# A change to a kernel

A Trainium2 kernel in raw Bass. Each change is traced through the code before it is run; then its result is given, and at the end why.

## The inputs

From the reference program:

~~~python
D_MODEL = 2048
BATCH = 1
SEQ = 256
DEPTH = 2
DEC_BATCH = 8
DEC_SEQ = 1
PAST_LEN = 2048
PAGE_SIZE = 128
N_EVEN = (DEPTH + 1) // 2
N_ODD = DEPTH // 2
N_HEADS = 16
HEAD_DIM = 96
KV_HEADS = 4
HPG = N_HEADS // KV_HEADS
ATT_W = N_HEADS * HEAD_DIM
KVW = 2 * KV_HEADS * HEAD_DIM
CMP_BLOCK = 32
SEL_BLOCK = 64
SEL_RATIO = SEL_BLOCK // CMP_BLOCK
TOP_K = 16
WINDOW = 512
SEL_QBLK = 32
WIN_QBLK = 128
ROPE_THETA = 10000.0
SCALE = HEAD_DIM ** -0.5
FORCE = 1e9
NEG = -1e30
CONV_CH = D_MODEL // 4
CONV_W = 31
POOL_CH = D_MODEL // 4
POOL_WINDOWS = (2, 4, 8, 16)
POOL_GROUPS = len(POOL_WINDOWS)
POOL_GC = POOL_CH // POOL_GROUPS
POOL_STATE = max(POOL_WINDOWS) - 1
SGU_CH = D_MODEL - POOL_CH
SGU_GROUPS = 4
SGU_GC = SGU_CH // SGU_GROUPS
CHUNK = 128
D_FF = 4 * D_MODEL
ALPHA = (2 * DEPTH) ** 0.25
BETA = (8 * DEPTH) ** -0.25
LN_EPS = 1e-5
EVEN_IN = ATT_W + 3 * KVW + 3 * N_HEADS + 2 * CONV_CH
EVEN_CAT = ATT_W + CONV_CH
ODD_IN = POOL_CH + 2 * SGU_CH
~~~

The reference program's inputs, by name, type and shape:

~~~text
x_prompt: float32 [1, 256, 2048]
x_sample: float32 [8, 1, 2048]
cache_cmp_kv: float32 [1, 160, 128, 2, 4, 96]
cache_sel_kv: float32 [1, 160, 128, 2, 4, 96]
cache_win_kv: float32 [1, 8, 512, 2, 4, 96]
state_conv: float32 [1, 8, 30, 512]
state_pool: float32 [1, 8, 15, 512]
page_table: int32 [8, 16]
w_in_even: float32 [1, 2048, 4912]
w_out_even: float32 [1, 2048, 2048]
cmp_pe_k: float32 [1, 32, 96]
cmp_pe_v: float32 [1, 32, 96]
cmp_w_k: float32 [1, 96, 96]
cmp_w_v: float32 [1, 96, 96]
conv_w: float32 [1, 31, 512]
conv_b: float32 [1, 512]
conv_ln_g: float32 [1, 512]
conv_ln_b: float32 [1, 512]
w_in_odd: float32 [1, 2048, 3584]
w_out_odd: float32 [1, 2048, 2048]
pool_w: float32 [1, 4, 128, 128]
pool_scale: float32 [1, 512]
sgu_ln_g: float32 [1, 1536]
sgu_ln_b: float32 [1, 1536]
sgu_w: float32 [1, 4, 128, 128]
sgu_b: float32 [1, 4, 128]
mlp_w1: float32 [2, 2048, 8192]
mlp_w2: float32 [2, 8192, 2048]
ln_mix_g: float32 [2, 2048]
ln_mix_b: float32 [2, 2048]
ln_ffn_g: float32 [2, 2048]
ln_ffn_b: float32 [2, 2048]
~~~

## The kernel

This version passes the check below. Parts that the changes do not touch are left out, as marked.

~~~python
import numpy as np
import concourse.bass as bass
from concourse import mybir
from concourse.alu_op_type import AluOpType as ALU
from contextlib import ExitStack
from collections import namedtuple
from itertools import islice
F32 = mybir.dt.float32
F32R = mybir.dt.float32r
I32 = mybir.dt.int32
ACT = mybir.ActivationFunctionType
AX = mybir.AxisListType
D = 2048
SEQ = 256
# ... lines 15 to 17 left out
HEADS, HD, KVH = 16, 96, 4
HPG = HEADS // KVH
ATT = HEADS * HD
KVW = 2 * KVH * HD
KW = KVH * HD
PAGES = 16
NCB = 64
CONV_W = 31
# ... lines 26 to 46 left out
pg0 pg1 pg2 pg3 ptab_in page_ready page_reduced pg_evac sum_mm sum_copied tok_pair tok_copied ts_ready ts_copied
gate_tr gate_copied conv_in rows_mm rows_copied rope_done kv_rot q_tr q_split qz_done cmp_mm cmp_p cmp_gs pick_done imp_read lift_done pc_tr pc_copied
# ... lines 49 to 55 stand in the diff
win_out odd_in pool_in vtr vcopied vn_done wst_done mix_mm mix_ev pool_d pool_mm sgs_tr
std_in std_out padded kv_out stored x_out dve_step act_step""".split()
Semaphores = namedtuple("Semaphores", SEMS)
def build(nc, io):
    with ExitStack() as ctx:
        base = nc.sbuf_base + (-nc.sbuf_base) % 32
        room = (nc.sbuf_usable_end - base) // 128 * 128 - 128
        ctx.enter_context(nc.sbuf_tensor("whole_buffer", [128, room // 4], F32))
# ... lines 64 to 74 left out
        new = Region(0, room)
# ... lines 76 to 78 left out
        stage = new("stage", [128, 4, NT])
# ... lines 80 to 102 left out
        tok = a("tok", [128, 2, ATT + 3 * KVW])
# ... lines 104 to 127 left out
        uext = late("uext", [128, 4, SEQ + CONV_W - 1])
# ... lines 129 to 148 left out
        ckp = b("ckp", [HD, 32])
        ovr = b("ovr", [128, HD])
        ocf = b("ocf", [128, HD])
# ... lines 152 to 157 left out
        kmore = nc.alloc_sbuf_tensor_at("kmore", [128, 2, 4 * KW], F32, offset=base + a.at["tsam"])
        c2 = Region(region_c, region_b)
        qpt = c2("qpt", [HD, 2, 8, 128])
        otok0 = c2("otok0", [128, ATT])
        pp0 = c2("pp0", [128, 512])
        ktp = c2("ktp", [HD, 2, 2, SEQ])
        ptp = c2("ptp", [128, 2, 512])
        otok1 = c2("otok1", [128, ATT])
# ... lines 166 to 173 stand in the diff
        VALUE0 = 40
        def place(u):
# ... lines 176 to 208 left out
        psa = ctx.enter_context(nc.psum_tensor("psa", [128, 4, 512], F32))
        psm = ctx.enter_context(nc.psum_tensor("psm", [128, 4, 512], F32))
# ... lines 211 to 217 left out
        def Pm(name, lo=0, hi=None, parts=128):
            return param[0:parts, POFF[name] + lo:POFF[name] + (PARAM[name] if hi is None else hi)]
        ident = C("ident")
        ones = C("ones")
        Q0, KC0, KS0, KWN0 = 0, ATT, ATT + KVW, ATT + 2 * KVW
# ... lines 223 to 232 left out
        def _(sp):
# ... lines 234 to 280 left out
            for u in range(40):
# ... lines 282 to 286 left out
                to, at = slot(VALUE0 + u), kin[place(VALUE0 + u)]
# ... lines 288 to 311 left out
        def _(pool):
# ... lines 313 to 330 left out
            for u in range(8, 40):
# ... lines 332 to 336 left out
                for q in (2, 3):
                    at = PAGES * request(u) + 4 * (u // 8 - 1) + q
# ... lines 339 to 341 left out
            for u in range(8, 40):
                pool.wait_ge(s.v_used, before(VALUE0 + u) - VALUE0 + 1)
                for q in (2, 3):
                    at = PAGES * ((u - 8) // 4) + 4 * (u % 4) + q
# ... lines 346 to 377 left out
        def _(pe):
# ... lines 379 to 470 left out
            def gates():
# ... lines 472 to 475 left out
                mm(psm[0:32, 0, 96:144], hg[0:48, 4, NT - 32:NT], ident[0:48, 0:48], start=True, stop=True).then_inc(s.gate_tr, 1)
            def sample_rows():
# ... lines 478 to 480 left out
                def place(g, f, col, h, off):
                    d = 0
                    while d < HD:
                        tile, c = divmod(f + d, 128)
                        n, w = tile % 4, min(128 - c, HD - d)
                        at = one_hot(g, h)
# ... lines 487 to 500 left out
                for h in range(HPG):
                    for g in (0, 2, 1, 3):
                        at = one_hot(g, h)
# ... lines 504 to 507 left out
            def last_hooks(p, n):
# ... lines 509 to 516 left out
                if p == 3 and n == 3:
                    pe.wait_ge(s.rows_copied, 1)
                    nc.tensor.transpose(psm[0:HD, 0, 256:384], rows[:, 0, :], ident).then_inc(s.q_tr, 1)
            group(8, xhi, xlo, None, last_hooks)
            def query_hooks(p, n):
# ... lines 522 to 533 left out
                if p == 1:
                    pe.wait_ge(s.qz_done, 1)
                    pe.wait_ge(s.sum_copied, 8)
                    for r in range(NB):
                        for g in range(KVH):
# ... lines 539 to 542 left out
                if p == 3:
                    pe.wait_ge(s.lift_done, 1)
                    pe.wait_ge(s.rows_copied, 1)
# ... lines 546 to 561 stand in the diff
                            pe.wait_ge(kin[place(u)], landed(u))
                            if u >= 8:
                                pe.wait_ge(kin_p[place(u)], landed_p(u))
                        key = slot(u).rearrange("p (q t n) -> p q t n", q=4, t=3)
                        ins = mm(psa[32 * n:32 * n + 32, c % 2, :], qzr[:, t, e, 32 * n:32 * n + 32], key[:, :, t, :],
                                 start=(e == 0 and t == 0), stop=(e == 1 and t == 2), skip_group_check=True)
                        if t == 2:
                            ins.then_inc(s.k_used, 1)
            def turn_keys(c):
                pe.wait_ge(s.k_copied, c + 1)
                mm(psa[:, c % 2, :], C("perm"), ktmp[:], start=True, stop=True).then_inc(s.k_turned, 1)
            def values(u):
# ... lines 574 to 579 left out
                if u == 0:
                    pe.wait_ge(s.ocmp_copied, 1)
                    pe.wait_ge(s.t_cp, swin_event + 1)
# ... lines 583 to 586 left out
                if u >= 8 and r == 0:
                    pe.wait_ge(s.t_cp, sel_event + c + 1)
# ... lines 589 to 599 left out
            def flip_bank():
                if flips["n"] >= 2:
                    pe.wait_ge(s.t_cp, flips["n"] - 1)
                return psm[:, flips["n"] % 2, :]
            def flipped(last):
                last.then_inc(s.t_mm, 1)
                flips["n"] += 1
            def flip_queries(g, t, src):
                out = flip_bank()
                for h in range(HPG):
                    last = nc.tensor.transpose(out[0:HD, 128 * h:128 * h + 128], src[:, h * HD:(h + 1) * HD], ident)
                flipped(last)
            def plain_queries(g):
                for t in range(2):
                    flip_queries(g, t, tok[:, t, Q0 + g * KW:Q0 + (g + 1) * KW])
            def turned_queries(g):
                pe.wait_ge(s.q_rot, g + 1)
                for t in range(2):
                    flip_queries(g, t, tok[:, t, Q0 + g * KW:Q0 + (g + 1) * KW])
            def prompt_keys(g):
                out = flip_bank()
                for kind, off in enumerate((KS0, KWN0)):
                    for t in range(2):
# ... lines 623 to 638 stand in the diff
                for r in range(NB):
                    for g in range(KVH):
                        lo = 32 * strip_of(g, r)
                        last = mm(psm[lo:lo + 32, 3, 0:HD], qz[:, r, lo:lo + 32], psumv[:, r, g * HD:(g + 1) * HD],
                                  start=(r == 0), stop=(r == NB - 1))
                last.then_inc(s.ov_mm, 1)
            def compressed_turn():
                pe.wait_ge(s.ov_copied, 1)
                nc.tensor.transpose(psm[0:HD, 3, 128:256], ovr[:], ident).then_inc(s.ov_tr, 1)
            def compressed_output():
                pe.wait_ge(s.ov_turned, 1)
# ... lines 650 to 662 stand in the diff
            mm(psm[0:HD, 2, 0:32], Pm("wck", parts=HD), sump[:], start=True, stop=True)
            for g in range(KVH):
# ... lines 665 to 687 stand in the diff
                last = nc.tensor.transpose(out[:, 128 * i:128 * i + 128],
                                           pc[:, i].rearrange("p m n -> p (m n)"), ident)
# ... lines 690 to 696 stand in the diff
                for t in range(2):
# ... lines 698 to 705 stand in the diff
                    pe.wait_ge(s.t_cp, query_event)
# ... lines 707 to 711 left out
                for h in range(nh):
                    last = mm(psa[:, 2 + i % 2, w * h:w * h + w], qpt[:, g % 2, 4 * t + h0 + h, :], ktp[:, g % 2, kind, 0:w],
# ... lines 714 to 721 left out
            def outputs(i, event):
                g, kind, t, h0, nh = part(i)
                pe.wait_ge(s.t_cp, event + 1)
# ... lines 725 to 732 left out
            def turn_pair(m, bank, done):
                pe.wait_ge(s.otok_done, done)
                for k in range(2):
                    for t in range(2):
                        c = 128 * (2 * m + k)
                        last = nc.tensor.transpose(bank[:, 256 * k + 128 * t:256 * k + 128 * t + 128], otok[t][:, c:c + 128], ident)
                last.then_inc(s.cat_tr, 1)
            def keep_busy(n):
                pe.wait_ge(s.s_read, 24)
                for _ in range(n):
                    mm(psa[:, 3, 0:128], ident, ident, start=True, stop=True)
            query_event = flips["n"]
            events = {}
# ... lines 746 to 757 stand in the diff
                if i % 6 == 3 and i < 18:
                    prompt_keys(i // 6 + 1)
                if i % 6 == 4 and i < 18:
                    turned_queries(i // 6 + 1)
                    query_event = flips["n"]
                if i == 2:
                    pe.wait_ge(s.win_exp, 1)
                    swin_event = flips["n"]
                    out = flip_bank()
# ... lines 767 to 773 stand in the diff
                        out = flip_bank()
                        for n in range(4):
# ... lines 776 to 793 stand in the diff
                    turn_pair(0, psm[:, 3, :], 1)
                if i == 20:
                    pe.wait_ge(s.conv_y, 5)
                    turn_pair(1, psa[:, 0, :], 1)
# ... lines 798 to 809 left out
            pe.wait_ge(s.t_cp, flips["n"])
# ... lines 811 to 845 left out
            def norm():
# ... lines 847 to 856 left out
                for n in range(4):
                    mm(psa[:, n, 0:NT], ones[0:1, :], mean[0:1, :], start=False, stop=True).then_inc(s.z_cent, 1)
# ... lines 859 to 944 left out
        def _(act):
# ... lines 946 to 976 left out
            def stage_group(G, nt=4, out=True):
                for n in range(nt):
# ... lines 979 to 982 left out
                    A(stage[:, n, :], psa[:, n, 0:NT], ACT.Copy).then_inc(s.bank_free, 1)
# ... lines 984 to 989 left out
            def ts_copy(j):
                act.wait_ge(s.ts_ready, j)
                A(tsam[:, bass.ds(j - 1, 1), :], psm[:, 1, 0:128].rearrange("p (a n) -> p a n", a=1), ACT.Copy).then_inc(s.ts_copied, 1)
# ... lines 993 to 1019 left out
            A(hg[0:48, 4, :], psa[0:48, 2, 0:NT], ACT.Sigmoid).then_inc(s.bank_free, 1)
            def glu_a(n, bank, G):
                act.wait_ge(s.bank_done, 4 * G + bank + 1)
                A(uext[:, n, CONV_W - 1:], psa[:, bank, 0:SEQ], ACT.Copy).then_inc(s.act_step, 1)
# ... lines 1024 to 1032 left out
            A(tg[:], psm[0:32, 0, 96:144], ACT.Copy).then_inc(s.gate_copied, 1)
            A(gt[:].rearrange("p t n -> p (t n)"), psm[:, 0, 0:96], ACT.Copy).then_inc(s.gate_copied, 1)
# ... lines 1035 to 1037 left out
            A(rows[:, 0, :], psm[:, 2, 0:HD], ACT.Copy).then_inc(s.act_step, 1)
            A(sg[:, 0:3], psm[:, 0, 144:147], ACT.Copy).then_inc(s.act_step, 1)
            A(rows[:, 1:6, :].rearrange("p a d -> p (a d)"), psm[:, 2, 0:480], ACT.Copy).then_inc(s.rows_copied, 1)
# ... lines 1041 to 1043 left out
            A(hg[:, 0, :], psa[:, 3, 0:NT], ACT.Sigmoid).then_inc(s.bank_free, 1)
            act.wait_ge(s.q_tr, 1)
            A(qtr[:], psm[0:HD, 0, 256:384], ACT.Copy).then_inc(s.qt_copied, 1)
# ... lines 1047 to 1049 left out
            for n in range(3):
                act.wait_ge(s.bank_done, 37 + n + (n == 2))
                A(hg[:, 1 + n, :], psa[:, n, 0:NT], ACT.Sigmoid).then_inc(s.bank_free, 1 if n < 2 else 2)
            act.wait_ge(s.pc_tr, 1)
            pflat = qz[:].rearrange("p a b -> p (a b)")
            A(bass.AP(pflat.tensor, pflat.offset, [list(pflat.ap[0]), [32, KVH], [132, NB], [1, 4]]),
              psm[:, 2, 0:128].rearrange("p (g a b) -> p g a b", g=KVH, b=4), ACT.Copy).then_inc(s.pc_copied, 1)
            act.wait_ge(s.pk_mm, 1)
            A(sump[:], psm[0:HD, 3, 0:32], ACT.Copy).then_inc(s.act_step, 1)
# ... lines 1059 to 1063 left out
            def flip_copy(dst, parts=128, cols=512):
                n = flips["n"]
                act.wait_ge(s.t_mm, n + 1)
                A(dst, psm[0:parts, n % 2, 0:cols], ACT.Copy).then_inc(s.t_cp, 1)
                flips["n"] += 1
            def queries_copy(g):
                for t in range(2):
                    flip_copy(qpt[:, g % 2, 4 * t:4 * t + 4, :].rearrange("p i n -> p (i n)"), HD)
            def keys_copy(g):
                if g >= 2:
                    act.wait_ge(s.s_mm, 6 * (g - 1))
                flip_copy(ktp[:, g % 2].rearrange("p k n -> p (k n)"), HD)
            def rows_copy(c):
                act.wait_ge(s.k_used, 8 * c + 8)
                if c:
                    act.wait_ge(s.k_turned, c)
                A(ktmp[:], psa[:, c % 2, :], ACT.Copy).then_inc(s.k_copied, 1)
# ... lines 1081 to 1112 stand in the diff
                    flip_copy(ptp[:, (i - 1) % 2, :])
                if i % 6 == 3 and i < 18:
                    keys_copy(i // 6 + 1)
                if i % 6 == 4 and i < 18:
                    g = i // 6 + 1
                    if g == 1:
                        act.wait_ge(s.sc_mm, 4)
# ... lines 1120 to 1124 left out
                if i < 24:
# ... lines 1126 to 1128 left out
                    for h in range(nh):
                        c = 4 * (i % 4) + h
                        ins = A(pp[i % 2][:, w * h:w * h + w], pp[i % 2][:, w * h:w * h + w], ACT.Exp, bias=stp[:, c:c + 1],
# ... lines 1132 to 1134 left out
                    ins.then_inc(s.p_exp, 1)
                if i == 1:
# ... lines 1137 to 1160 stand in the diff
            act.wait_ge(s.v_used, 40)
            act.wait_ge(s.conv_z, 4)
            A(xhi[:, 12:16, 0:NT], stage[:], ACT.Copy).then_inc(s.cat_hi, 1)
# ... lines 1164 to 1167 left out
            A(xhi[:, 0:12, SEQ:NT].rearrange("p (g k) n -> p k g n", k=3),
              psm[:, 1, 0:96].rearrange("p (k g n) -> p k g n", k=3, g=4), ACT.Copy).then_inc(s.cat_hi, 1)
# ... lines 1170 to 1172 left out
            def residual(i, src, scale):
                act.wait_ge(s.x_in, 32)
                A(yacc[:, 4 * i:4 * i + 4, :], src[:, 4 * i:4 * i + 4, :], ACT.Copy, scale=scale).then_inc(s.y_init, 1)
# ... lines 1176 to 1189 left out
            def fold(L):
                G2 = (G_MLP0, G_OIN, G_MLP1)[L] - 2
                G3, Gn = G2 + 1, G2 + 2
                def high(k0):
                    act.wait_ge(s.z_cent, 4 * L + 4)
                    for k in range(k0, k0 + 4):
                        A(xhi[:, k, 0:NT], yacc[:, k, :], ACT.Identity, scale=gain(L, k)).then_inc(s.z_hi, 1)
                later(G2)
                A(xhi[:, :, NT:NT + 2], Pm("ln", 32 * L, 32 * L + 32).rearrange("p (a k) -> p k a", a=2), ACT.Copy).then_inc(s.z_edge, 1)
# ... lines 1199 to 1223 left out
            def whole(L, i, dst, done):
                act.wait_ge(s.z_norm, 4 * L + i + 1)
                if done is not s.x_fin:
                    for k in range(4 * i, 4 * i + 4):
                        A(x[:, k, :], yacc[:, k, :], ACT.Identity, scale=gain(L, k),
                          bias=Pm("ln", 32 * L + 16 + k, 32 * L + 17 + k)).then_inc(s.act_step, 1)
                for k in range(4 * i, 4 * i + 4):
                    ins = A(dst[:, k, :], yacc[:, k, :], ACT.Identity, scale=alph[:, 32 * L + k:32 * L + k + 1],
                            bias=alph[:, 32 * L + 16 + k:32 * L + 17 + k])
# ... lines 1233 to 1236 left out
            def norm(G):
# ... lines 1238 to 1247 left out
                for k0, m in CHUNKS[:-1]:
                    for k in range(k0, k0 + m):
                        act.wait_ge(s.ln_norm, k0 + m)
                        A(x[:, k, :], yacc[:, k, :], ACT.Identity, scale=gain(3, k),
                          bias=Pm("ln", 96 + 16 + k, 96 + 17 + k)).then_inc(s.ln_x, 1)
# ... lines 1253 to 1260 left out
            def normal_high(L, i):
                act.wait_ge(s.y_init, 4 + 4 * L + i + 1)
                A(nhi[:, 4 * i:4 * i + 4, :], x[:, 4 * i:4 * i + 4, :], ACT.Copy).then_inc(s.z_hi, 1)
# ... lines 1264 to 1288 left out
            def mlp(G0, L, hb):
                def products(f, lo, hi):
                    with act.Fori(lo, hi) as g:
                        later(G0 + f * 8 + g)
                        split(G0 + f * 8 + g + 1, 0)
                        split(G0 + f * 8 + g + 1, 1)
# ... lines 1295 to 1384 left out
        def _(dve):
# ... lines 1386 to 1392 left out
            def step(ins):
                steps["n"] += 1
                ins.then_inc(s.dve_step, 1)
                dve.wait_ge(s.dve_step, steps["n"])
# ... lines 1397 to 1499 left out
            V.tensor_tensor(qsplit[:], bc(rows[:, 1:2, :], 128, KVH, HD),
                            bc(C("own").rearrange("p (g a) -> p g a", a=1), 128, KVH, HD), ALU.mult).then_inc(s.q_split, 1)
            split(9, 1)
            def spread(q, n):
                zflat = q[0:HD].rearrange("p a b -> p (a b)")
                dst = bass.AP(zflat.tensor, zflat.offset, [list(zflat.ap[0]), [32, KVH], [132, NB], [1, 4]])
                V.tensor_copy(dst, psm[0:HD, 0, 128 * n:128 * n + 128].rearrange("p (g a b) -> p g a b", g=KVH, b=4)).then_inc(s.qz_done, 1)
# ... lines 1507 to 1536 left out
            V.reduce_sum(imp[:], psm[:, 1, 0:NCB].rearrange("p (a b) -> p a b", b=2), AX.X).then_inc(s.imp_read, 1)
            dve.wait_ge(s.imp_read, 1)
# ... lines 1539 to 1547 left out
            def query_rope(g):
                dve.wait_ge(s.t_mm, 2 * g + 2)
                if g:
                    dve.wait_ge(s.q_rot, g)
                q = tok[:, :, Q0 + g * KW:Q0 + (g + 1) * KW].rearrange("p t (h d) -> p t h d", d=HD)
                t1 = qtmp[:, 0].rearrange("p (t h d) -> p t h d", t=2, h=HPG)
                t2 = qtmp[:, 1].rearrange("p (t h d) -> p t h d", t=2, h=HPG)
                V.tensor_tensor(t1, q[:, :, :, 0:48], angles("sinp"), ALU.mult)
                step(V.tensor_tensor(t2, q[:, :, :, 48:96], angles("sinp"), ALU.mult))
                V.tensor_tensor(q[:, :, :, 0:48], q[:, :, :, 0:48], angles("cosp"), ALU.mult)
                step(V.tensor_tensor(q[:, :, :, 48:96], q[:, :, :, 48:96], angles("cosp"), ALU.mult))
                V.tensor_tensor(q[:, :, :, 0:48], q[:, :, :, 0:48], t2, ALU.subtract)
                V.tensor_tensor(q[:, :, :, 48:96], q[:, :, :, 48:96], t1, ALU.add).then_inc(s.q_rot, 1)
            dve.wait_ge(s.pk_mm, 1)
# ... lines 1562 to 1571 left out
            for n in range(4):
                V.tensor_tensor(uext[:, n, CONV_W - 1:], uext[:, n, CONV_W - 1:], hg[:, n, 0:SEQ], ALU.mult).then_inc(s.glu_done, 1)
                V.tensor_tensor(usx[:, n, :, CONV_W - 1], unew[:, n, :], hg[:, n, SEQ:NT], ALU.mult).then_inc(s.glu_done, 1)
            dve.wait_ge(s.glu_done, 8)
            for n in range(4):
                step(V.tensor_tensor(rt[:].rearrange("p (b w) -> p b w", w=CONV_W), usx[:, n, :, :],
                                     bc(Pm("cw", n * CONV_W, (n + 1) * CONV_W).rearrange("p (a w) -> p a w", a=1), 128, NB, CONV_W),
# ... lines 1579 to 1597 stand in the diff
                    V.tensor_scalar(swin[:], psa[:, 0, :], SCALE, None, ALU.mult).then_inc(s.k_evac, 1)
                    dve.wait_ge(s.k_evac, 1)
                    step(V.reduce_max(st[:, 8:9], swin[:], AX.X))
                    step(V.tensor_tensor(st[:, 9:10], st[:, 8:9], st[:, 2:3], ALU.max))
                    V.tensor_scalar(st[:, 10:11], st[:, 9:10], -1.0, None, ALU.mult)
                    V.tensor_scalar(st[:, 3:4], st[:, 2:3], st[:, 9:10], None, ALU.subtract).then_inc(s.win_ready, 1)
                    return
                n = c - 1
                V.scalar_tensor_tensor(srow[:, 512 * n:512 * n + 512].rearrange("p (a b) -> p a b", b=64),
                                       psa[:, c % 2, :].rearrange("p (a b) -> p a b", b=64), SCALE,
                                       bc(selm[:, 8 * n:8 * n + 8].rearrange("p (a b) -> p a b", b=1), 128, 8, 64),
                                       ALU.mult, ALU.add).then_inc(s.k_evac, 1)
                dve.wait_ge(s.k_evac, c + 1)
                step(V.reduce_max(st[:, 24 + n:25 + n], srow[:, 512 * n:512 * n + 512 + (n == 3)], AX.X))
                if n == 3:
                    step(V.reduce_max(st[:, 29:30], st[:, 24:28], AX.X))
                    V.tensor_scalar(st[:, 28:29], st[:, 29:30], -1.0, None, ALU.mult).then_inc(s.sel_ready, 1)
            dve.wait_ge(s.pk_copied2, 1)
            V.tensor_tensor(cvblk[:].rearrange("p (h d) -> p h d", d=HD),
# ... lines 1617 to 1624 stand in the diff
                                             bc(C("cmpadd", 8 * t, 8 * t + 8).rearrange("p (a n) -> p a n", a=1), 128, 16, 8),
# ... lines 1626 to 1629 left out
            step(V.reduce_max(stp[:, 32:64], pc8, AX.X))
# ... lines 1631 to 1638 stand in the diff
                                      bc(C("cmpmul", 8 * t, 8 * t + 8).rearrange("p (a n) -> p a n", a=1), 128, 16, 8), ALU.mult)
# ... lines 1640 to 1642 left out
            step(V.reduce_sum(fc, pc8, AX.X))
# ... lines 1644 to 1652 stand in the diff
                    o = 2 * g + t
                    dve.wait_ge(s.pv_mm, o + 1)
                    V.tensor_tensor(otok[t][:, g * KW:(g + 1) * KW].rearrange("p (h d) -> p h d", d=HD),
# ... lines 1656 to 1662 stand in the diff
                dve.wait_ge(s.s_mm, i + 1)
# ... lines 1664 to 1666 left out
                V.scalar_tensor_tensor(v, psa[:, 2 + i % 2, :].rearrange("p (h n) -> p h n", h=nh), SCALE,
# ... lines 1668 to 1672 left out
            def weights_event(i):
                n = 12 + i
                n += 1 if i >= 2 else 0
# ... lines 1676 to 1682 stand in the diff
                f = stp[:, c:c + nh]
                dve.wait_ge(s.p_exp, i + 1)
# ... lines 1685 to 1701 left out
            def own_rows(ph):
                dve.wait_ge(s.dve_step, steps["n"])
                dve.wait_ge(s.v_used, (4, 8, 24, 40)[ph])
                src = psm[:, 3, 0:KW] if ph % 2 == 0 else psa[:, 1, 0:KW]
                f = bc(st[:, 32 + 4 * ph:36 + 4 * ph].rearrange("p (r a) -> p r a", a=1), 128, 4, HD)
                V.tensor_tensor(otmp[:].rearrange("p (r d) -> p r d", d=HD), src.rearrange("p (r d) -> p r d", d=HD),
                                f, ALU.mult).then_inc(s.o_half, 1)
                dve.wait_ge(s.o_half, ph + 1)
                to = orow[:] if ph == 0 else rt[:, 0:HD]
                step(V.tensor_reduce(to, otmp[:].rearrange("p (r d) -> p d r", d=HD), AX.X, ALU.add))
                if ph == 3:
                    V.tensor_tensor(orow[:], orow[:], rt[:, 0:HD], ALU.add).then_inc(s.o_row, 1)
                elif ph:
                    step(V.tensor_tensor(orow[:], orow[:], rt[:, 0:HD], ALU.add))
# ... lines 1716 to 1721 left out
            def pair_low(m, bank, high, done, n):
                dve.wait_ge(s.cat_hi, high)
# ... lines 1724 to 1733 stand in the diff
                    collect(i - 2)
                if i == 12:
                    dve.wait_ge(s.ocmp_copied, 1)
                    for src, f in ((ocf[:], sg[:, 0:1]), (rows[:, 4, :], st[:, 12:13]), (rows[:, 5, :], st[:, 11:12])):
# ... lines 1738 to 1774 stand in the diff
                    own_rows(2)
                if i in (20, 21, 22):
                    pair_low(i - 20, psa[:, 0, :] if i == 21 else psm[:, 3, :], i - 19, s.cat_src, 1)
# ... lines 1778 to 1780 left out
            V.tensor_tensor(xlo[:, 0:12, SEQ:NT].rearrange("p (g k) n -> p k g n", k=3),
                            psm[:, 1, 0:96].rearrange("p (k g n) -> p k g n", k=3, g=4),
                            xhi[:, 0:12, SEQ:NT].rearrange("p (g k) n -> p k g n", k=3).bitcast(F32), ALU.subtract).then_inc(s.x_ready, 4)
# ... lines 1784 to 1786 left out
            V.tensor_tensor(xlo[:, 12:16, 0:NT], stage[:], xhi[:, 12:16, 0:NT].bitcast(F32), ALU.subtract).then_inc(s.x_ready, 4)
            split(G_EOUT, 1)
            def add_group(G, g):
                for n in range(4):
                    dve.wait_ge(s.bank_done, 4 * G + n + 1)
                    y = yacc[:, bass.ds(4 * g + n, 1), :]
                    V.tensor_tensor(y, psa[:, n:n + 1, 0:NT], y, ALU.add).then_inc(s.bank_free, 1)
# ... lines 1794 to 1807 left out
            def fold(G0, L, y):
# ... lines 1809 to 1853 left out
                for n in range(4):
                    dve.wait_ge(s.bank_done, 4 * G3 + n + 1)
                    V.tensor_tensor(yacc[:, 12 + n, :], psa[:, n, 0:NT], yacc[:, 12 + n, :], ALU.add).then_inc(s.bank_free, 1)
# ... lines 1857 to 1989 left out
            def mlp(G0, L, hb, y):
# ... lines 1991 to 1999 left out
                def products(f, lo=0):
                    with dve.Fori(lo, 4) as g:
                        product(G0 + f * 8 + g + 4, g)
# ... lines 2003 to 2240 left out
    ins = dict(
        w=np.concatenate(groups, 0),
        x=tokens.T.reshape(KT, 128, NT).transpose(1, 0, 2).reshape(128, KT * NT),
        const=const, tri=tri, param=par,
        pe=np.tile(np.concatenate([v["cmp_pe_k"][0], v["cmp_pe_v"][0]], 1), (4, 1)),
        ptab=v["page_table"].reshape(1, NB * PAGES),
# ... lines 2247 to 2259 left out
    ins = {k: np.ascontiguousarray(a) for k, a in ins.items()}
# ... lines 2261 to 2286 left out
~~~

## The check

Each version is built for the chip and then run in the instruction-level simulator with its race detector on. The run must end, and the outputs must be finite and agree with the reference within bounds. A version can fail by a data race, a semaphore race, a deadlock, NaN or inf, wrong values, a read of memory that it has not written, or a refusal by the build. The simulator fills memory that was never written with NaN and refuses most reads of bytes that still belong to an earlier tile.

## Change 1, to the kernel above

~~~diff
--- before.py
+++ after.py
@@ -49,7 +49,7 @@
 qt_copied ov_mm ov_copied ov_tr ov_turned ocmp_mm ocmp_copied tri_in k0 k1 k2 k3 k4 k5 k6 k_used k_copied k_turned k_evac win_ready win_exp sel_ready sel_exp
 kq0 kq1 kq2 kq3 kq4 kq5 kq6 v_used o_half o_row
 ln_norm ln_x z_sum z_mean z_cent z_sq z_hi z_edge z_part z_tot z_norm x_fin gb_done ev_done od_done y_init
-glu_done conv_sum conv_mean conv_sq conv_var conv_sig conv_y conv_z
+glu_done conv_sum conv_mean conv_sq conv_var conv_sig conv_y conv_z conv_prod conv_add
 pk_prod pk_mm pk_copied pk_mm2 pk_copied2 cv_blk sc_mm sc_read gexp gcexp gp_done q_rot
 t_mm t_cp s_mm s_read s_max p_exp pv_mm o_read
 cat_src cat_hi cat_tr otok_done relu_done sq_done hh_done hid_ready
@@ -166,8 +166,14 @@
         pp1 = c2("pp1", [128, 512])
         otok, pp = (otok0, otok1), (pp0, pp1)
         ocs = hg[0:HD, 4, 0:128]
+        prod = nc.alloc_sbuf_tensor_at("prod", [128, 3, 4, SEQ], F32, offset=base + new.at["x"])
         psums = nc.alloc_sbuf_tensor_at("psums", [128, KW], F32, offset=base + a.at["hg"] + NT * 4)
         stp = hg[:, 4, 136:264]
+        KEYS_AT = {1: 7, 3: 8, 5: 9}
+        SEL_AT = 8
+        SUMS = (2, 2, 1, 1, 1, 1, 1, 1, 2, 2, 1, 2, 2, 2, 1)
+        def value_slots(i):
+            return (2, 1) if i in (6, 9, 12, 15) else (1, 1) if 6 <= i < 24 else (0, 0)
         def part(i):
             g, kind, sub = i // 6, i // 3 % 2, i % 3
             return g, kind, min(sub, 1), (0, 0, 2)[sub], (4, 2, 2)[sub]
@@ -546,16 +552,16 @@
                     mm(psm[:, 1, 0:NCB], C("gsum"), plift[:], start=True, stop=True).then_inc(s.cmp_gs, 1)
                     nc.tensor.transpose(psm[:, 2, 0:128], pcx[:], ident).then_inc(s.pc_tr, 1)
             group(9, xhi, xlo, None, query_hooks)
-            def keys(j):
+            def keys(j, rounds=(0, 1, 2)):
                 c, e = divmod(j, 2)
                 if j == 0:
                     pe.wait_ge(s.qz_done, 2)
-                if e == 0:
+                if e == 0 and rounds[0] == 0:
                     if c < 2:
                         pe.wait_ge(s.bank_free, 4 * (G_EOUT - 1) + c + 1)
                     else:
                         pe.wait_ge(s.k_evac, c - 1)
-                for t in range(3):
+                for t in rounds:
                     for n in range(4):
                         u = 4 * j + n
                         if t == 0:
@@ -623,16 +629,28 @@
                         last = nc.tensor.transpose(out[0:HD, 256 * kind + 128 * t:256 * kind + 128 * t + 128],
                                                    tok[:, t, off + g * HD:off + (g + 1) * HD], ident)
                 flipped(last)
+            def block_score(g, i):
+                c = 128 * (i // 4) + 32 * g + 8 * (i % 4)
+                return mm(psa[:, 3, c:c + 8], qpt[:, g % 2, i, :], ckp[:, 8 * g:8 * g + 8], start=True, stop=True)
             def block_scores(g):
                 pe.wait_ge(s.t_cp, 2 * g + 2)
-                if g == 0:
+                for i in range(8):
+                    last = block_score(g, i)
+                last.then_inc(s.sc_mm, 1)
+            def queries_and_blocks(g):
+                pe.wait_ge(s.t_cp, 2 * g)
+                if g == 1:
                     pe.wait_ge(s.pk_copied2, 1)
                     pe.wait_ge(s.bank_free, 4 * G_EOUT)
-                for i in range(8):
-                    c = 128 * (i // 4) + 32 * g + 8 * (i % 4)
-                    last = mm(psa[:, 3, c:c + 8], qpt[:, g % 2, i, :], ckp[:, 8 * g:8 * g + 8],
-                              start=True, stop=True)
-                last.then_inc(s.sc_mm, 1)
+                for t in range(2):
+                    out = flip_bank()
+                    for h in range(HPG):
+                        scored = block_score(g - 1, 4 * t + h)
+                        q = Q0 + g * KW + h * HD
+                        last = nc.tensor.transpose(out[0:HD, 128 * h:128 * h + 128], tok[:, t, q:q + HD], ident)
+                    flipped(last)
+                    if t:
+                        scored.then_inc(s.sc_mm, 1)
             def compressed_sums():
                 pe.wait_ge(s.pk_copied, 1)
                 pe.wait_ge(s.pc_copied, 1)
@@ -650,13 +668,14 @@
                 mm(psm[:, 3, 256:256 + HD], ocs, Pm("wcv", parts=HD), start=True, stop=True).then_inc(s.ocmp_mm, 1)
             keys(0)
             pe.wait_ge(s.pk_prod, 1)
+            pe.wait_ge(s.imp_read, 1)
             for t in range(2):
                 for i in range(8):
                     last = mm(psm[0:HD, 3, i * 8 + 4 * t:i * 8 + 4 * t + 4], cprod[:, t, i * HD:(i + 1) * HD], C("blkz", 28, 32),
                               start=True, stop=True)
-            last.then_inc(s.pk_mm, 1)
-            pe.wait_ge(s.imp_read, 1)
-            plain_queries(0)
+                if t:
+                    last.then_inc(s.pk_mm, 1)
+                flip_queries(0, t, tok[:, t, Q0:Q0 + KW])
             keys(1)
             pe.wait_ge(s.pk_copied, 1)
             pe.wait_ge(s.pc_copied, 1)
@@ -665,23 +684,22 @@
                 last = mm(psm[32 * g:32 * g + 32, 2, 64:64 + HD], sumr[:, g, :], Pm("wcv", parts=HD),
                           start=True, stop=True)
             last.then_inc(s.pk_mm2, 1)
-            for g in range(KVH):
-                if g < 3:
-                    plain_queries(g + 1)
-                block_scores(g)
-                if g == 1:
-                    keys(2)
-                    turn_keys(0)
+            queries_and_blocks(1)
+            turn_keys(0)
+            keys(2)
+            queries_and_blocks(2)
+            compressed_sums()
+            queries_and_blocks(3)
             keys(3)
-            compressed_sums()
+            block_scores(3)
+            compressed_turn()
+            turned_queries(0)
+            turn_keys(1)
+            compressed_output()
             keys(4)
-            compressed_turn()
-            turn_keys(1)
-            turned_queries(0)
-            compressed_output()
-            keys(5)
             pe.wait_ge(s.kv_rot, 2)
             prompt_keys(0)
+            keys(5)
             pe.wait_ge(s.gp_done, 1)
             out = flip_bank()
             for i in range(2):
@@ -690,7 +708,6 @@
             block_event = flips["n"]
             flipped(last)
             turn_keys(2)
-            keys(6)
             pe.wait_ge(s.t_cp, block_event + 1)
             pe.wait_ge(s.cv_blk, 1)
             for g in range(KVH):
@@ -698,8 +715,8 @@
                     if g or t:
                         pe.wait_ge(s.o_read, 2 * g + t)
                     mm(psm[:, 2, 0:KW], pct[32 * g:32 * g + 32, t, :], cvblk[32 * g:32 * g + 32, :], start=True, stop=True).then_inc(s.pv_mm, 1)
-                if g == 1:
-                    keys(7)
+                    if 2 <= 2 * g + t < 5:
+                        keys(6, (2 * g + t - 2,))
             def scores(i):
                 g, kind, t, h0, nh = part(i)
                 if i % 6 == 0:
@@ -746,12 +763,12 @@
             for i in range(26):
                 if i < 24:
                     scores(i)
-                if i in (0, 2):
-                    keys(8 + i // 2)
-                if i in (1, 3):
-                    turn_keys(3 + i // 2)
-                if 4 <= i < 24:
+                if i in KEYS_AT:
+                    keys(KEYS_AT[i])
+                for _ in range(value_slots(i)[0]):
                     values(next(value_units))
+                if i in (2, 6):
+                    turn_keys(3 + i // 6)
                 if 1 <= i <= 24:
                     events[i - 1] = flips["n"]
                     flip_weights(i - 1)
@@ -767,7 +784,7 @@
                     for n in range(4):
                         last = nc.tensor.transpose(out[:, 128 * n:128 * n + 128], swin[:, 128 * n:128 * n + 128], ident)
                     flipped(last)
-                if i == 6:
+                if i == SEL_AT:
                     sel_event = flips["n"]
                     for c in range(4):
                         pe.wait_ge(s.sel_exp, c + 1)
@@ -776,18 +793,18 @@
                             last = nc.tensor.transpose(out[:, 128 * n:128 * n + 128],
                                                        srow[:, 512 * c + 128 * n:512 * c + 128 * n + 128], ident)
                         flipped(last)
-                if i == 13:
+                if i == 15:
                     pe.wait_ge(s.conv_sum, 1)
                     pe.wait_ge(s.k_evac, 5)
                     for n in range(4):
                         last = mm(psa[:, 0, 0:NT], ones, stage[:, n, :], start=(n == 0), stop=(n == 3))
                     last.then_inc(s.conv_mean, 1)
-                if i == 15:
+                if i == 17:
                     for n in range(4):
                         pe.wait_ge(s.conv_sq, n + 1)
                         last = mm(psa[:, 0, 0:NT], ones, hg[:, n, :], start=(n == 0), stop=(n == 3))
                     last.then_inc(s.conv_var, 1)
-                if 4 <= i < 24:
+                for _ in range(value_slots(i)[1]):
                     values(next(value_units))
                 if i == 19:
                     pe.wait_ge(s.o_half, 3)
@@ -1081,32 +1098,50 @@
             queries_copy(0)
             act.wait_ge(s.pk_mm2, 1)
             A(ckp[:], psm[0:HD, 2, 0:32], ACT.Copy).then_inc(s.pk_copied2, 1)
+            rows_copy(0)
             queries_copy(1)
-            rows_copy(0)
-            for g in (2, 3):
-                act.wait_ge(s.sc_mm, g - 1)
-                queries_copy(g)
-            rows_copy(1)
+            act.wait_ge(s.sc_mm, 1)
+            queries_copy(2)
             act.wait_ge(s.ov_mm, 1)
             A(ovr[:], psm[:, 3, 0:HD], ACT.Copy).then_inc(s.ov_copied, 1)
+            act.wait_ge(s.sc_mm, 2)
+            queries_copy(3)
+            act.wait_ge(s.glu_done, 8)
+            conv_products = iter(range(CONV_W))
+            def products(m):
+                for w in islice(conv_products, m):
+                    if w >= 4:
+                        act.wait_ge(s.conv_add, w - 3)
+                    for n in range(4):
+                        tap = Pm("cw", n * CONV_W + w, n * CONV_W + w + 1)
+                        if w == 0:
+                            ins = A(stage[:, n, 0:SEQ], uext[:, n, 0:SEQ], ACT.Identity, scale=tap, bias=Pm("cb", n, n + 1))
+                        else:
+                            ins = A(prod[:, w % 3, n, :], uext[:, n, w:w + SEQ], ACT.Copy, scale=tap)
+                        ins.then_inc(s.conv_prod, 1)
+            products(2)
+            rows_copy(1)
             act.wait_ge(s.ov_tr, 1)
             A(ocs, psm[0:HD, 3, 128:256], ACT.Copy).then_inc(s.ov_turned, 1)
             act.wait_ge(s.sc_mm, 3)
             queries_copy(0)
-            act.wait_ge(s.ocmp_mm, 1)
-            A(ocf[:], psm[:, 3, 256:256 + HD], ACT.Copy).then_inc(s.ocmp_copied, 1)
             act.wait_ge(s.gexp, 1)
             A(pc[:].rearrange("p t m n -> p (t m n)"), pc[:].rearrange("p t m n -> p (t m n)"), ACT.Exp)\
                 .then_inc(s.gcexp, 1)
+            act.wait_ge(s.ocmp_mm, 1)
+            A(ocf[:], psm[:, 3, 256:256 + HD], ACT.Copy).then_inc(s.ocmp_copied, 1)
+            products(1)
+            keys_copy(0)
+            products(1)
             rows_copy(2)
-            keys_copy(0)
             flip_copy(pct[:].rearrange("p a n -> p (a n)"), 128, 256)
+            products(4 + SUMS[0])
             def pair_high(m, bank, turned):
                 act.wait_ge(s.cat_tr, turned)
                 A(xhi[:, 2 * m:2 * m + 2, 0:SEQ], bank.rearrange("p (k n) -> p k n", k=2), ACT.Copy).then_inc(s.cat_hi, 1)
             for i in range(25):
-                if i in (0, 3):
-                    rows_copy(3 + i // 3)
+                if i in (2, 6):
+                    rows_copy(3 + i // 6)
                 if i >= 1:
                     if i >= 3:
                         act.wait_ge(s.pv_mm, 8 + i - 2)
@@ -1137,24 +1172,26 @@
                     act.wait_ge(s.win_ready, 1)
                     A(swin[:], swin[:], ACT.Exp, bias=st[:, 10:11], accum_out=st[:, 5:6]).then_inc(s.act_step, 1)
                     A(st[:, 6:7], st[:, 3:4], ACT.Exp).then_inc(s.win_exp, 1)
-                if i == 5:
+                if i == 7:
                     act.wait_ge(s.sel_ready, 1)
                     for c in range(4):
                         e = 512 * c + 512 + (c == 3)
                         A(srow[:, 512 * c:e], srow[:, 512 * c:e], ACT.Exp, bias=st[:, 28:29], accum_out=st[:, 16 + c:17 + c])\
                             .then_inc(s.sel_exp, 1)
-                if i == 6:
+                if i == SEL_AT:
                     for c in range(4):
                         flip_copy(pts[:, 4 * c:4 * c + 4, :].rearrange("p a n -> p (a n)"))
-                if i == 14:
+                if i + 1 < len(SUMS):
+                    products(SUMS[i + 1])
+                if i == 16:
                     for n in range(4):
                         act.wait_ge(s.conv_y, n + 1)
                         A(hg[:, n, :], stage[:, n, :], ACT.Square).then_inc(s.conv_sq, 1)
-                if i == 16:
+                if i == 18:
                     root(1, rstd[:])
                 if i in (19, 20, 21):
                     pair_high(i - 19, psa[:, 0, :] if i == 20 else psm[:, 3, :], i - 18)
-                if i == 20:
+                if i == 21:
                     for n in range(4):
                         act.wait_ge(s.conv_y, 4 + n + 1)
                         A(hg[:, n, :], stage[:, n, :], ACT.Sigmoid).then_inc(s.conv_sig, 1)
@@ -1579,19 +1616,14 @@
                                      ALU.mult))
                 step(V.reduce_sum(stage[:, n, SEQ:NT], rt[:].rearrange("p (b w) -> p b w", w=CONV_W), AX.X))
                 step(V.tensor_scalar(stage[:, n, SEQ:NT], stage[:, n, SEQ:NT], Pm("cb", n, n + 1), None, ALU.add))
-            tap_order = iter([(w, n) for w in range(CONV_W) for n in range(4)])
-            def taps(m):
-                for w, n in islice(tap_order, m):
-                    tap = Pm("cw", n * CONV_W + w, n * CONV_W + w + 1)
-                    if w == 0:
-                        ins = V.tensor_scalar(stage[:, n, 0:SEQ], uext[:, n, 0:SEQ], tap, Pm("cb", n, n + 1), ALU.mult, ALU.add)
-                    else:
-                        ins = V.scalar_tensor_tensor(stage[:, n, 0:SEQ], uext[:, n, w:w + SEQ], tap, stage[:, n, 0:SEQ],
-                                                     ALU.mult, ALU.add)
-                    if w == CONV_W - 1 and n == 3:
-                        ins.then_inc(s.conv_sum, 1)
-                    elif n == 3:
-                        step(ins)
+            conv_sums = iter(range(1, CONV_W))
+            def tap_sums(m):
+                for w in islice(conv_sums, m):
+                    dve.wait_ge(s.conv_prod, 4 * w + 4)
+                    if w > 1:
+                        dve.wait_ge(s.conv_add, w - 1)
+                    V.tensor_tensor(stage[:, :, 0:SEQ], stage[:, :, 0:SEQ], prod[:, w % 3], ALU.add)\
+                        .then_inc(s.conv_add if w < CONV_W - 1 else s.conv_sum, 1)
             def bank_out(c):
                 dve.wait_ge(s.k_turned, c + 1)
                 if c == 0:
@@ -1617,8 +1649,7 @@
                             bc(psm[:, 2, 64:64 + HD].rearrange("p (h d) -> p h d", h=1), 128, HPG, HD),
                             bc(C("hsel").rearrange("p (h d) -> p h d", d=1), 128, HPG, HD), ALU.mult).then_inc(s.cv_blk, 1)
             query_rope(1)
-            taps(16)
-            query_rope(2)
+            tap_sums(1)
             dve.wait_ge(s.sc_mm, 4)
             for t in range(2):
                 ins = V.scalar_tensor_tensor(pc[:, t], psa[:, 3, 128 * t:128 * t + 128].rearrange("p (m n) -> p m n", n=8), SCALE,
@@ -1631,8 +1662,6 @@
             V.tensor_tensor(pc8, pc8, bc(stp[:, 32:64].rearrange("p (i a) -> p i a", a=1), 128, 32, 8), ALU.subtract)\
                 .then_inc(s.gexp, 1)
             bank_out(0)
-            taps(8)
-            query_rope(3)
             dve.wait_ge(s.gcexp, 1)
             for t in range(2):
                 ins = V.tensor_tensor(pc[:, t], pc[:, t],
@@ -1644,9 +1673,8 @@
             step(V.tensor_scalar(fc, fc, 1e-30, None, ALU.max))
             step(V.reciprocal(fc, fc))
             step(V.tensor_tensor(fc.rearrange("p (t m) -> p t m", t=2), fc.rearrange("p (t m) -> p t m", t=2), gt[:, :, 0:16], ALU.mult))
-            taps(12)
             bank_out(1)
-            taps(28)
+            tap_sums(3)
             bank_out(2)
             for g in range(KVH):
                 for t in range(2):
@@ -1656,7 +1684,8 @@
                                     psm[:, 2, 0:KW].rearrange("p (h d) -> p h d", d=HD),
                                     bc(stp[:, 64 + 16 * t + 4 * g:68 + 16 * t + 4 * g].rearrange("p (h a) -> p h a", a=1), 128, HPG, HD),
                                     ALU.mult).then_inc(s.o_read, 1)
-                    taps(5)
+                    if t:
+                        tap_sums(1)
             def mask_scores(i):
                 g, kind, t, h0, nh = part(i)
                 w = 128 * (t + 1)
@@ -1676,7 +1705,7 @@
                 for g in range(1, KVH):
                     n += 1 if i >= 6 * g - 3 else 0
                     n += 2 if i >= 6 * g - 2 else 0
-                return n + (4 if i >= 6 else 0)
+                return n + (4 if i >= SEL_AT else 0)
             def collect(i):
                 g, kind, t, h0, nh = part(i)
                 c = 16 + 4 * (i % 4)
@@ -1724,10 +1753,10 @@
                 V.tensor_tensor(xlo[:, 2 * m:2 * m + 2, 0:SEQ], bank.rearrange("p (k n) -> p k n", k=2),
                                 xhi[:, 2 * m:2 * m + 2, 0:SEQ].bitcast(F32), ALU.subtract).then_inc(done, n)
             for i in range(26):
-                if i == 4:
-                    bank_out(4)
                 if i < 24:
                     mask_scores(i)
+                if i == 7:
+                    bank_out(4)
                 if i == 25:
                     dve.wait_ge(s.o_row, 1)
                 if i >= 2:
@@ -1738,37 +1767,39 @@
                         step(V.scalar_tensor_tensor(orow[:], src, f, orow[:], ALU.mult, ALU.add))
                 if i == 24:
                     own_rows(3)
-                if i < 4:
-                    taps(5)
-                if i == 1:
+                if i < len(SUMS):
+                    tap_sums(SUMS[i])
+                if i in (5, 11):
+                    query_rope(2 + i // 11)
+                if i == 3:
                     bank_out(3)
                 if i == 3:
                     dve.wait_ge(s.win_exp, 1)
                     step(V.tensor_tensor(st[:, 5:6], st[:, 5:6], st[:, 6:7], ALU.add))
                     own_factors(0, 2, 5, st[:, 6:7], 32)
-                if i == 6:
+                if i == 8:
                     own_rows(0)
+                if i == 10:
+                    own_rows(1)
                 if i == 9:
-                    own_rows(1)
-                if i == 7:
                     dve.wait_ge(s.sel_exp, 4)
                     step(V.reduce_sum(st[:, 4:5], st[:, 16:20], AX.X))
                     own_factors(1, 1, 4, srow[:, 2048:2049], 40)
-                if i == 14:
+                if i == 16:
                     dve.wait_ge(s.conv_mean, 1)
                     step(V.tensor_scalar(mean[:], psa[:, 0, 0:NT], 1.0 / 512, None, ALU.mult))
                     for n in range(4):
                         V.tensor_tensor(stage[:, n, :], stage[:, n, :], mean[:], ALU.subtract).then_inc(s.conv_y, 1)
-                if i == 16:
+                if i == 18:
                     dve.wait_ge(s.conv_var, 1)
                     inverse_root(V.tensor_scalar(rstd[:], psa[:, 0, 0:NT], 1.0 / 512, EPS, ALU.mult, ALU.add), rstd[:])
-                if i in (16, 18, 19, 20):
-                    n = (16, 18, 19, 20).index(i)
+                if i in (18, 19, 20, 21):
+                    n = i - 18
                     step(V.tensor_tensor(stage[:, n, :], stage[:, n, :], rstd[:], ALU.mult))
                     V.tensor_scalar(stage[:, n, :], stage[:, n, :], Pm("clg", n, n + 1), Pm("clb", n, n + 1), ALU.mult, ALU.add)\
                         .then_inc(s.conv_y, 1)
-                if i in (21, 22):
-                    for n in (2 * i - 42, 2 * i - 41):
+                if i in (22, 23):
+                    for n in (2 * i - 44, 2 * i - 43):
                         dve.wait_ge(s.conv_sig, n + 1)
                         V.tensor_tensor(stage[:, n, :], stage[:, n, :], hg[:, n, :], ALU.mult).then_inc(s.conv_z, 1)
                 if i == 17:
~~~

### Trace

1. The hunks, in order.
 - Semaphores `conv_prod` and `conv_add` are added.
 - `prod` [128,3,4,256] F32 (12,288 bytes per partition) is laid over the bytes of `x`; tables `KEYS_AT`, `SEL_AT`, `SUMS` and `value_slots` appear.
 - `keys` gains `rounds`.
 - `block_score` and `queries_and_blocks` touch psa bank 3, psm banks 0/1, `sc_mm`.
 - The `imp_read` wait moves up, and `pk_mm` matmuls interleave with query flips.
 - PE order of keys, turns and compressed steps changes; `keys(6)` is split over the `pv_mm` loop.
 - The PE main loop gets new places for keys, values, turns, selection flips and convolution statistics.
 - ACT: copies are reordered, and `products` forms the convolution taps.
 - DVE: `taps` becomes `tap_sums`; ropes 2 and 3 move into the loop; later events shift by about two iterations.

2. Do PE and ACT agree on the flip order? PE: queries 0 are flips 0,1; groups 1 to 3 are 2 to 7; turned queries 0 are 8,9; `prompt_keys(0)` is 10; the block weights are 11. ACT copies queries 0,1,2,3,0, then `keys_copy(0)`, then `pct`: 0 to 11 in the same order. In the loop both move the four selection flips to `SEL_AT` = 8, and `weights_event` adds 4 from that index. The order agrees.

3. Can `qpt` be overwritten early? `queries_and_blocks(1)` waits `t_cp` >= 2 and reads `qpt[:,0]` for block 0; at t=1 `scored.then_inc(s.sc_mm, 1)`. ACT does `wait_ge(s.sc_mm, 1)` before `queries_copy(2)` refills slot 0. Group 2 waits `t_cp` >= 4 and its count 2 precedes `queries_copy(3)`. Count 3 precedes the turned copy into slot 0. Within a group, the scores and flips use different banks, and `ckp` is covered by `pk_copied2`. Closed by those waits.

4. Does the earlier `imp_read` wait close a cycle? DVE increments `imp_read` before its printed `dve.wait_ge(s.pk_mm, 1)`, so no edge runs from the new `pk_mm` back to `imp_read` in the printed lines. ACT's `sump` copy waits `pk_mm`, and `queries_copy(0)` follows; the flips need only `flip_bank`, which does not wait for the first two.

5. Key banks. `turn_keys(0)` needs `k_copied` 1; ACT's `rows_copy(0)` needs `k_used` 8, given by keys 0 and 1. `keys(4)` waits `k_evac` >= 1, from `bank_out(0)`, which follows `gexp`; `gexp` follows `sc_mm` 4, and PE issues `block_scores(3)` earlier. `keys(6)` rounds run at 2g+t = 2,3,4 and wait `k_evac` >= 2; DVE ran `bank_out(1)` before its o_read loop. Keys 7, 8, 9 follow at i = 1,3,5; `turn_keys(3)`, `turn_keys(4)` at 2 and 6; ACT's `rows_copy` is at 2 and 6 too; DVE's `bank_out(3)`, `bank_out(4)` are at 3 and 7. `sel_ready` is then waited by ACT at 7, and PE flips at 8. No cycle appears here.

6. Values: 3 units at each of i = 6,9,12,15 is 12; 2 at each of the other 14 indices in 6..23 is 28. The total of 40 matches `v_used` 40.

7. Ropes: `query_rope(2)` at DVE i=5 precedes PE's `turned_queries(2)` at i=10; `query_rope(3)` at i=11 precedes PE i=16. Their `t_mm` waits, 6 and 8, are met before the loop.

8. `prod` slots. Tap w writes slot w%3, last used by w-3, and waits `conv_add` >= w-3 for w >= 4. For w=3 the slot was not used, since w=0 goes to `stage`. The sum for w=1 waits `conv_prod` 8, which covers the `stage` initialisation. Thus reuse is ordered. Whether the later load of `x` stays clear of `prod` depends on SP lines left out; `residual` waits `x_in` 32, and no more can be said.

9. Count the DVE sums. `conv_sums` is 1..30. Before the loop: `tap_sums(1)` gives w=1, `tap_sums(3)` gives 2..4, and `if t: tap_sums(1)` over four g gives 5..8. `SUMS` is 2+2, six ones, 2+2, 1, 2+2+2, 1 = 22 over 15 entries. So 8 + 22 = 30: the last sum, at i=14, is w=30, and it increments `conv_sum`.

10. Count the ACT products. The range is 0..30, 31 taps. Before the loop: `products(2)` gives 0,1; `products(1)` gives 2; `products(1)` gives 3; `products(4 + SUMS[0])` is 6 taps, 4..9. Ten taps so far. In the loop, `if i + 1 < len(SUMS): products(SUMS[i + 1])` runs for i = 0..13 and takes `SUMS[1..14]`, 22 - 2 = 20 taps: 10..29. The total is 30 taps, and tap 30 is left in the iterator. Is there another call? `products` and `conv_products` are new names of this change, so every call must be in the diff; the `products` in `mlp` is another local function. No further call exists.

11. First and middle trips, to see whether the lag matters sooner. The pre-loop product w=9 waits `conv_add` 6, reached at g=1, t=1 of DVE's loop; that needs `pv_mm` 4, whose PE side waits for the `pct` copy, and ACT does that copy before `products(6)`. At DVE i=0 the sums are 9 and 10; product 10 comes from ACT at i=0, after `p_exp`, whose input `mask_scores(0)` precedes the sums. At i=7, S = 10 with entries 0..7, so sums reach 18; ACT through i=7 has reached 7+12 = 19. In general DVE needs 8+S(i) and ACT at i has made up to 7+S(i)+`SUMS[i+1]`, at least 8+S(i). Every i up to 13 is served.

12. Last trip. At DVE i=14, `tap_sums(1)` takes w=30 and executes `dve.wait_ge(s.conv_prod, 4 * w + 4)`, that is 124. ACT's increments are four per tap for 30 taps, 120 in all. The wait can never be met. `conv_sum` is then never incremented, so PE stops at i=15 on `pe.wait_ge(s.conv_sum, 1)`. ACT then runs out of inputs: no further `mask_scores` comes from DVE, and at i=16 it would also wait on `conv_y`.

13. Remaining places: the convolution's later steps in the diff moved later together (DVE 16, 18..23; ACT 16, 18, 21; PE 15, 17), all after the stuck wait.

14. Weighing: the unseen `x` load is only a possible fault, while the missing tap is arithmetic and stops every schedule. The forecast is that DVE will stand at 120 of 124 on `conv_prod`, so the version will deadlock before any output is completed.

Verdict before the run: it deadlocks (chance of passing: 4 in 100).

### Result

The version deadlocked.

~~~text
DeadlockException: Deadlock detected!
simulate(): machine quiescent with 13 timeline(s) still parked — deadlock:
  The program has branches, so an instruction said to be still to come may never run.
  Core 0: DVE is stuck at I-18859 (EventSemaphore, just before kernel.py:1625): conv_prod (Sem205) is 120 and must be >= 124. Everything found on this core that adds to it has run; ACT I-16339 (Activation, kernel.py:1120) is the last in program order.
  Core 0: SP is stuck at I-2385 (TensorLoad, kernel.py:269): v_used (Sem178) is 23 and must be >= 24. PE I-7089 (Matmult, kernel.py:601) would add 1, but comes 21 instructions after I-7067, where PE is stuck; 16 more instructions would add to it.
  Core 0: PL is stuck at I-4328 (TensorLoad, kernel.py:352): v_used (Sem178) is 23 and must be >= 24. PE I-7089 (Matmult, kernel.py:601) would add 1, but comes 21 instructions after I-7067, where PE is stuck; 16 more instructions would add to it.
  Core 0: PE is stuck at I-7067 (EventSemaphore, just before kernel.py:800): conv_sum (Sem198) is 0 and must be >= 1. DVE I-18860 (TensorTensor, kernel.py:1625) would add 1, but comes 1 instruction after I-18859, where DVE is s
~~~

## Trying a fix

Steps 9, 10 and 12 found it: DVE needs `conv_prod` 124 for tap 30, while ACT stands at 120. The repair must supply the 31st tap; the prologue call is chosen because tap 0 belongs to no sum, yet its quota counts it.

~~~diff
--- before.py
+++ after.py
@@ -1136,5 +1136,5 @@
             rows_copy(2)
             flip_copy(pct[:].rearrange("p a n -> p (a n)"), 128, 256)
-            products(4 + SUMS[0])
+            products(5 + SUMS[0])
             def pair_high(m, bank, turned):
                 act.wait_ge(s.cat_tr, turned)
~~~

ACT now makes taps 0 to 10 before the loop and 20 in it, so `conv_prod` ends at 124. Prologue tap 10 waits for `conv_add` 7, given by the third group of the `pv_mm` loop, which needs nothing later from ACT. In the loop the highest wait is 7+S(i), within the 8+S(i) sums of DVE's same trip. The left-out load of `x` over `prod`, and the shifted later events, remain the risk. Chance of passing: 66 in 100.

The patched version passed the check.

The run confirms the count: the patched version ends, with outputs in bounds and no race reported, though it was not run on a chip. The patch cures the fault and gives up no part of the change. By the printed waits the extra tap could also be drawn earlier, with `products(3)` in place of `products(2)`; that form was not run. The forecast's unseen `x` load brought no reported race. The reordering hunks were not tested singly.

## Why change 1 failed

A wait for a count passes only if the increments of the whole program reach that count, so where a producer and a consumer draw from separate iterators, the producer's total must reach at least the highest count for which the consumer waits. The waits in the code give this rule.

Before the change, `taps` formed and added each tap of each channel tile in one DVE instruction, drawn from one iterator, so no engine waited for a tap product that another engine had to make.

A chip would hang too: the Trainium skill's page on debugging hangs names unsatisfiable semaphore waits as a usual cause. No chip was run.

The trace in hindsight. The verdict before the run was right. Steps 9, 10 and 12 decided it, and PE halted on `conv_sum` as step 12 said. Step 6's slot table also fits the 23 in the message: 21 units through i = 14, plus two at i = 15. Step 8 left open whether the `x` load stays clear of `prod`, since its SP lines are left out; the patched version has the same overlay and no race was reported there, which settles it for the simulator only.

To carry over. When a change splits one engine's loop into a producer and a consumer that draw from separate iterators in scheduled pieces, add up every draw on each side to the last trip and compare the final wait value with the total increments.
